# A change to a kernel

A Trainium2 kernel in Tile. Each change is traced through the code before it is run; then its result is given, and at the end why.

## The inputs

From the reference program:

~~~python
D_MODEL = 1024
BATCH = 1
SEQ = 128
DEPTH = 2
DEC_BATCH = 1
DEC_SEQ = 512
PAST_LEN = 128
GRID_W = 64
Q_BLOCK = 128
HA = 4
DA = 64
HB = 8
KVB = 2
DB = 64
HC = 8
DC = 64
NA_ROWS = 8
NA_COLS = 16
D_FF = 4 * D_MODEL
N_BRANCH = 3
ROPE_BASE = 10000.0
EPS = 1e-6
NEG = -1e30
QA = 2 * HA * DA
KA = 2 * HA * DA
VA = HA * 2 * DA
QB = HB * DB
KB = KVB * DB
VB = KVB * DB
QC = HC * DC
KC = HC * DC
VC = HC * DC
D_IN = QA + KA + VA + QB + KB + VB + QC + KC + VC + N_BRANCH * D_MODEL
SPLIT_IDX = (QA, QA + KA, QA + KA + VA, QA + KA + VA + QB, QA + KA + VA + QB + KB,
             QA + KA + VA + QB + KB + VB, QA + KA + VA + QB + KB + VB + QC,
             QA + KA + VA + QB + KB + VB + QC + KC, QA + KA + VA + QB + KB + VB + QC + KC + VC)
OUT_A = HA * 2 * DA
OUT_B = HB * DB
OUT_C = HC * DC
kernel_name = "hybrid_diffusion_parallel_mixer_step"
~~~

The reference program's inputs, by name, type and shape:

~~~text
x_prompt: float32 [1, 128, 1024]
x_sample: float32 [1, 512, 1024]
c: float32 [1, 1024]
cache_a_k: float32 [1, 2, 128, 8, 64]
cache_a_v: float32 [1, 2, 128, 4, 128]
cache_b_k: float32 [1, 2, 128, 2, 64]
cache_b_v: float32 [1, 2, 128, 2, 64]
cache_c_k: float32 [1, 2, 128, 8, 64]
cache_c_v: float32 [1, 2, 128, 8, 64]
c_ctx: float32 [1024]
w_mod: float32 [2, 1024, 6144]
b_mod: float32 [2, 6144]
g_norm1: float32 [2, 1024]
g_norm2: float32 [2, 1024]
w_in: float32 [2, 1024, 6912]
b_gate: float32 [2, 3072]
lambda_qk: float32 [2, 4, 64]
g_subln: float32 [2, 128]
g_qnorm: float32 [2, 64]
g_knorm: float32 [2, 64]
rel_bias: float32 [2, 8, 15, 31]
w_branch_a: float32 [2, 512, 1024]
w_branch_b: float32 [2, 512, 1024]
w_branch_c: float32 [2, 512, 1024]
w_out: float32 [2, 1024, 1024]
w_ff1: float32 [2, 1024, 4096]
w_ff2: float32 [2, 4096, 1024]
g_final: float32 [1024]
~~~

## The kernel

This version passes the check below. Parts that the changes do not touch are left out, as marked.

~~~python
import math
from contextlib import ExitStack
import numpy as np
import concourse.bacc as _bacc
import concourse.bass as bass
import concourse.tile as tile
from concourse import mybir
from concourse._compat import with_exitstack
F32 = mybir.dt.float32
F32R = mybir.dt.float32r
AF = mybir.ActivationFunctionType
ALU = mybir.AluOpType
AX = mybir.AxisListType
PSUM = bass.MemoryType.PSUM
DRAM = bass.MemoryType.DRAM
P = 128
DEPTH = 2
D = 1024
KT = 8
NLAT = 512
T = 640
NU = 10
UW = 384
EPS = 1e-6
NEG = -1e30
GW = 64
ROWS = 8
CW = 768
PW = 384
HALVES = ((0, 256), (256, 640))
MLP_GROUPS = (4, 4, 4, 4, 4, 4, 4, 2, 2)
EVAC = 300
SLACK = 0
FILL = 100
LAST = 2
LAM_INIT = [0.8 - 0.6 * math.exp(-0.3 * l) for l in range(DEPTH)]
def f32(ap):
    return ap.bitcast(F32)
def f32r(ap):
    return ap.bitcast(F32R)
class Plan:
    CELL = 16
    HOP = {
        "PE": {"PE": 0, "DVE": 196, "ACT": 197, "POOL": 224, "SP": 100, "X": 0},
        "DVE": {"PE": 256, "DVE": 134, "ACT": 198, "POOL": 155, "SP": 100, "X": 0},
        "ACT": {"PE": 271, "DVE": 142, "ACT": 145, "POOL": 150, "SP": 100, "X": 0},
        "POOL": {"PE": 150, "DVE": 68, "ACT": 75, "POOL": 96, "SP": 100, "X": 0},
        "X": {"PE": 0, "DVE": 0, "ACT": 0, "POOL": 0, "SP": 0, "X": 0},
        "SP": {"PE": 0, "DVE": 0, "ACT": 0, "POOL": 0, "SP": 0, "X": 0},
    }
    def __init__(self, nc):
        self.nc = nc
        self.ops = []
        self.writer = {}
        self.readers = {}
        self.bias = 0
        self.views = {}
    def view(self, pool, scratch, place, words):
        name = f"{place}_{len(self.views)}"
        ap = scratch.tile([P, words], F32, name=name)
        old = [v for v in self.views.values() if v["place"] == place]
        gate = None
        if old:
            gate = len(self.ops)
            self.ops.append(["X", 0.0, lambda R: None, set(old[-1]["used"]), 0, 0])
        self.views[ap.name] = {"place": place, "used": [], "gate": gate, "pool": pool, "words": words, "tile": None}
        return ap
    def real(self, ap):
        if not hasattr(ap, "ap"):
            return ap
        v = self.views.get(ap.name)
        if v is None:
            return ap
        if v["tile"] is None:
            v["tile"] = v["pool"].tile([P, v["words"]], F32, tag=v["place"], name=ap.name)
        r = bass.AP(v["tile"].tensor, ap.offset, ap.ap)
        return r if ap.dtype == F32 else r.bitcast(ap.dtype)
    def cells(self, ap):
# ... lines 79 to 97 left out
        where = ap.name if v is None else v["place"]
# ... lines 99 to 104 left out
        return [(where, q, x) for q in range(q0, q1 + 1) for x in cs]
    def add(self, eng, dur, fn, outs, ins, keys_out=(), keys_in=(), nbytes=0):
        i = len(self.ops)
        preds = set()
        rc, wc = list(keys_in), list(keys_out)
        for ap in list(ins) + list(outs):
            v = self.views.get(ap.name)
            if v is not None:
                v["used"].append(i)
                if v["gate"] is not None:
                    preds.add(v["gate"])
        for ap in ins:
            rc += self.cells(ap)
        for ap in outs:
            wc += self.cells(ap)
        for c in rc:
            w = self.writer.get(c)
            if w is not None:
                preds.add(w)
            self.readers.setdefault(c, []).append(i)
        for c in wc:
            w = self.writer.get(c)
            if w is not None:
                preds.add(w)
            r = self.readers.get(c)
            if r:
                preds.update(r)
                r.clear()
            self.writer[c] = i
        preds.discard(i)
        self.ops.append((eng, dur, fn, preds, nbytes, i + self.bias))
# ... lines 136 to 150 left out
        dma = 0.0
# ... lines 152 to 193 left out
    def issue(self):
        for i in self.schedule():
            self.ops[i][2](self.real)
    @staticmethod
    def free(ap):
        n = 1
        for _, c in ap.ap[1:]:
            n *= c
        return n
    def mm(self, out, lhsT, rhs, start, stop):
        n = self.free(rhs)
        if rhs.dtype == F32R:
            d = max(n, 256) / 2.4
        else:
            d = 4 * max(n, 128) / 2.4
        self.add("PE", d, lambda R: self.nc.tensor.matmul(R(out), R(lhsT), R(rhs), start=start, stop=stop), [out], [lhsT, rhs])
    def tp(self, out, in_, ident):
        self.add("PE", 55 if in_.dtype == F32R else 108, lambda R: self.nc.tensor.transpose(R(out), R(in_), ident), [out], [in_, ident])
    def act(self, out, in_, func, bias=0.0, scale=1.0, accum=None):
        d = (61 if in_.space == PSUM else 112) / 1.2 + self.free(out) / 1.2
        kw = {"bias": bias, "scale": scale}
        ins, outs = [in_], [out]
        for v in (bias, scale):
            if hasattr(v, "ap"):
                ins.append(v)
                d += 93
        if accum is not None:
            kw["accum_out"] = accum
            outs.append(accum)
            d += 93
        self.add("ACT", d, lambda R: self.nc.scalar.activation(R(out), R(in_), func, **kw), outs, ins)
    def vec(self, name, out, ins, *args, two=False, extra=(), n=None, **kw):
        n = n or max(self.free(out), max(self.free(x) for x in ins))
        d = (66 + n * (0.5 if two else 1.0)) / 0.96 + 61 * sum(hasattr(x, "ap") for x in args)
        self.add("DVE", d, lambda R: getattr(self.nc.vector, name)(R(out), *map(R, ins), *args, **kw), [out] + list(extra),
                 list(ins) + [x for x in args if hasattr(x, "ap")])
    def tt(self, out, a, b, op):
        self.vec("tensor_tensor", out, (a, b), op)
    def ts(self, out, a, s1, s2, op0, op1):
        two = a.space != PSUM and out.space != PSUM
        self.vec("tensor_scalar", out, (a,), s1, s2, op0, op1, two=two)
    def stt(self, out, a, s, b, op0, op1):
        n = self.free(out)
        d = (66 + n) / 0.96 + (61 if hasattr(s, "ap") else 0)
        self.add("DVE", d, lambda R: self.nc.vector.scalar_tensor_tensor(R(out), R(a), s, R(b), op0, op1), [out],
                 [a, b] + ([s] if hasattr(s, "ap") else []))
    def copy(self, out, a):
        self.vec("tensor_copy", out, (a,), two=a.space != PSUM)
    def red(self, out, a, axis, op, **kw):
        self.vec("tensor_reduce", out, (a,), axis, op, **kw)
    def recip(self, out, a):
        self.vec("reciprocal", out, (a,))
    def ttr(self, out, a, b, accum):
        d = (66 + self.free(out)) / 0.96
        self.add("DVE", d, lambda R: self.nc.vector.tensor_tensor_reduce(
            out=out, in0=R(a), in1=R(b), scale=1.0, scalar=0.0, op0=ALU.mult, op1=ALU.add, accum_out=accum), [out, accum], [a, b])
    def memset(self, out, v):
        self.add("POOL", 60 + self.free(out) / 1.4, lambda R: self.nc.gpsimd.memset(R(out), v), [out], [])
    def pts(self, out, a, s1, s2, op0, op1):
        d = 100 + self.free(out) * 0.913
        for s in (s1, s2):
            if hasattr(s, "ap"):
                d += 93
        self.add("POOL", d, lambda R: self.nc.gpsimd.tensor_scalar(R(out), R(a), s1, s2, op0, op1), [out],
                 [a] + [s for s in (s1, s2) if hasattr(s, "ap")])
    def ptt(self, out, a, b, op):
        n = self.free(out)
        d = 230 + 165 * n if op == ALU.pow else 100 + 2.3 * n
        self.add("POOL", d, lambda R: self.nc.gpsimd.tensor_tensor(R(out), R(a), R(b), op), [out], [a, b])
    def dma(self, out, in_, keys_out=(), keys_in=()):
        nb = 1
        for _, c in (out if out.space != DRAM else in_).ap:
            nb *= c
        self.add("SP", 60, lambda R: self.nc.sync.dma_start(R(out), R(in_)), [out], [in_], keys_out, keys_in, nbytes=4 * nb)
class Slots:
    def __init__(self, mem, base, width, n):
        self.mem, self.width = mem, width
        self.idle = [base + i * width for i in range(n)]
    def get(self, n=None):
        b = self.idle.pop(0)
        return b, self.mem[:, b:b + (n or self.width)]
    def put(self, b):
        self.idle.append(b)
class Ring:
    def __init__(self, mem, base, width, n):
        self.mem, self.base, self.width, self.n, self.i = mem, base, width, n, 0
    def get(self, n=None):
        b = self.base + (self.i % self.n) * self.width
        self.i += 1
        return self.mem[:, b:b + (n or self.width)]
class Pieces:
    def __init__(self, places):
        self.places = places
        self.idle = list(range(len(places)))
    def get(self):
        i = self.idle.pop(0)
        return i, self.places[i]
    def put(self, i):
        self.idle.append(i)
class Bump:
    def __init__(self, mem, base, top):
        self.mem, self.at, self.top = mem, base, top
    def take(self, n):
        b = self.at
        self.at += n
        assert self.at <= self.top, (self.at, self.top)
        return b
    def tile(self, n):
        b = self.take(n)
        return self.mem[:, b:b + n]
    def ring(self, width, n):
        return Ring(self.mem, self.take(width * n), width, n)
    def slots(self, width, n):
        return Slots(self.mem, self.take(width * n), width, n)
UNIT0, UNIT1A, UNIT1B = 7040, 3840, 2048
R_WORDS = 128 + 20 * PW + 16 * T + 2 * 768 + 10 * 512
F_WORDS = 53200 - R_WORDS - UNIT0 - UNIT1A - UNIT1B
@with_exitstack
def hybrid_step(ctx: ExitStack, tc: tile.TileContext, a: dict):
    nc = tc.nc
    pool = ctx.enter_context(tc.tile_pool(name="sb", bufs=1))
    ppool = ctx.enter_context(tc.tile_pool(name="ps", bufs=1, space=PSUM))
    dpool = ctx.enter_context(tc.tile_pool(name="dr", bufs=1, space=DRAM))
    mf = pool.tile([P, F_WORDS], F32, name="mf")
    mr = pool.tile([P, R_WORDS], F32R, name="mr")
    scratch_nc = _bacc.Bacc("TRN2", target_bir_lowering=False, num_devices=1)
    scratch = ctx.enter_context(tile.TileContext(scratch_nc))
    psm = ppool.tile([P, 8, 512], F32, name="psm")
    xspill = dpool.tile([KT, P, T], F32, name="xspill")
    ospill = dpool.tile([12, P, T], F32, name="ospill")
    pl = Plan(nc)
    def view(place, words):
        with scratch.tile_pool(name="names", bufs=1) as names:
            return pl.view(pool, names, place, words)
    hybrid_plan(pl, a, mf, mr, view, psm, xspill, ospill)
    with tc.manual_schedule():
        pl.issue()
    return pl
def hybrid_plan(pl, a, mf, mr, view, psm, xspill, ospill):
    mm, tp, act, tt, ts, stt = pl.mm, pl.tp, pl.act, pl.tt, pl.ts, pl.stt
    perf, perr = Bump(mf, 0, F_WORDS), Bump(mr, 0, R_WORDS)
    identf = perf.tile(P)
    identr = perr.tile(P)
    cosT = perf.tile(256).rearrange("p (t d) -> p t d", t=4)
    sinT = perf.tile(256).rearrange("p (t d) -> p t d", t=4)
    gqk = perf.tile(DEPTH * 128).rearrange("p (l s d) -> p l s d", l=DEPTH, s=2)
    bgate = perf.tile(48).rearrange("p (l d) -> p l d", l=DEPTH)
    bmod = perf.tile(96).rearrange("p (l d) -> p l d", l=DEPTH)
    gn = perf.tile(48)[:, :40].rearrange("p (n k) -> p n k", n=5)
    gsub = perf.tile(16)[:, :DEPTH]
    nlam = perf.tile(16)[:, :DEPTH]
    rmean = perf.tile(16)[:, :1]
    mhalf = perf.tile(16)
    ccol = perf.tile(16)
    mod = [perf.tile(96).rearrange("p (d i) -> p d i", i=2) for _ in range(DEPTH)]
    nA = [perf.tile(32).rearrange("p (n k i) -> p n k i", n=2, k=8) for _ in range(DEPTH)]
    small = perf.ring(16, 64)
# ... lines 351 to 353 left out
    hh = [perr.tile(T) for _ in range(KT)]
    hl = [perr.tile(T) for _ in range(KT)]
    hpairs = list(zip(hh, hl))
    rbase, fbase = perr.at, perf.at
    def fmem():
        return Bump(mf, fbase, F_WORDS)
    def rmem():
        return Bump(mr, rbase, R_WORDS)
    fb = fmem()
    xs = [fb.tile(T) for _ in range(KT)]
    accs, tmps = fb.ring(384, 2), fb.ring(384, 4)
    wms = fb.ring(D, 2)
    junk = psm[:, 6:8].rearrange("p b n -> p (b n)")
    def banks(*ids):
        return [psm[:, i] for i in ids]
    class Banks:
        def __init__(self, ids, w=1):
            self.ids, self.w, self.i = ids, w, 0
        def get(self):
            b = self.ids[self.i % len(self.ids)]
            self.i += 1
            return psm[:, b] if self.w == 1 else psm[:, b:b + self.w]
    class Stream:
        def __init__(self):
            self.n = a["w"].shape[0] * (CW // PW)
            self.made = 0
            self.pieces = {}
            self.raw = None
            self.pos = 0
            self.where = "PD"
        def make(self, upto):
            while self.made < min(upto, self.n):
                i = self.made
                j = i % (CW // PW)
                if j == 0:
                    self.raw = raws.get()
                    pl.dma(self.raw, a["w"][i // (CW // PW)])
                src = self.raw[:, j * PW:(j + 1) * PW]
                hi, lo = whis.get(), wlos.get()
                e = self.where
                if e[0] == "A":
                    act(hi, src, AF.Copy)
                else:
                    pl.pts(hi, src, 1.0, 0.0, ALU.mult, ALU.add)
                if e[1] == "P" or (e[1] == "M" and i % 2):
                    pl.ptt(lo, src, f32(hi), ALU.subtract)
                else:
                    tt(lo, src, f32(hi), ALU.subtract)
                self.pieces[i] = (hi, lo)
                self.made += 1
        def get(self, width, ahead=4):
            c = self.pos
            self.pos += width
            i, off = divmod(c, PW)
            self.make(i + 1 + ahead)
            hi, lo = self.pieces[i]
            return hi[:, off:off + width], lo[:, off:off + width]
    ws = Stream()
    pl.dma(identf, a["ident"])
    pl.dma(ccol, a["ccol"])
    for k in range(KT):
        pl.dma(xs[k], a["x"][k])
    pl.copy(identr, identf)
    pl.memset(rmean, 1.0 / D)
    pl.memset(mhalf, -0.5)
    u0 = view("U0", UNIT0)
    u1 = view("U1A", UNIT1A)
    b0 = Bump(u1, 0, UNIT1A)
    lqk = b0.tile(DEPTH * 256).rearrange("p (l s d) -> p l s d", l=DEPTH, s=4)
    lprod = b0.tile(DEPTH * 128).rearrange("p (l s d) -> p l s d", l=DEPTH, s=2)
    lsum = b0.tile(16)[:, :2 * DEPTH].rearrange("p (l s) -> p l s", l=DEPTH)
    def conditioning(m):
        scv = m[:, :2 * D].rearrange("p (i d) -> p i d", i=2)
        sct = junk
        for i in range(2):
            pl.dma(scv[:, i], a["cvec"][i].partition_broadcast(P))
            act(sct, scv[:, i], AF.Tanh, scale=0.5)
            stt(scv[:, i], sct, 1.0, scv[:, i], ALU.add, ALU.mult)
            ts(scv[:, i], scv[:, i], 0.5, 0.0, ALU.mult, ALU.add)
        return scv
    def finish(m, src, l, part):
        tt(m, src, bmod[:, l, part * 8:part * 8 + 8].unsqueeze(2).to_broadcast([P, 8, 2]), ALU.add)
        if part in (1, 4):
            w_ = part // 4
            stt(nA[l][:, w_], m, 1.0, gn[:, 2 * l + w_, :].unsqueeze(2).to_broadcast([P, 8, 2]), ALU.add, ALU.mult)
        if part == 2:
            ts(m, m, 0.5, 0.0, ALU.mult, ALU.add)
    def first_modulation(wm, row):
        sc = small.get()
        act(sc, ccol, AF.Tanh, scale=0.5)
        stt(ccol, sc, 1.0, ccol, ALU.add, ALU.mult)
        ts(ccol, ccol, 0.5, 0.0, ALU.mult, ALU.add)
        for k in range(KT):
            w = wm.get()
            pl.dma(w, a["wmod0"][k])
            for j in range(4):
                mm(psm[0:2, j], ccol[:, 2 * k:2 * k + 2], w[:, j * 512:(j + 1) * 512], k == 0, k == KT - 1)
        for j in (2, 3, 0, 1):
            dst = row[0:2, j * 512:(j + 1) * 512]
            if j % 2:
                act(dst, psm[0:2, j], AF.Copy)
            else:
                pl.copy(dst, psm[0:2, j])
        for part, b in ((1, 6), (0, 7)):
            for k in range(8):
                c = part * D + k * P
                tp(psm[:, b, 2 * k:2 * k + 2], row[0:2, c:c + P], identf[0:2, 0:2])
            finish(mod[0][:, part * 8:part * 8 + 8, :], psm[:, b, :16].rearrange("p (k i) -> p k i", i=2), 0, part)
    def modulation(wm, scv, l, parts):
        for part in parts:
            for k in range(8):
                b = part * 8 + k
                w = (wms if wm is None else wm).get()
                pl.dma(w, a["wmod"][l, b])
                for i in range(2):
                    pl.ttr(junk, w, scv[:, i], mod[l][:, b, i:i + 1])
                yield
            m = mod[l][:, part * 8:part * 8 + 8, :]
            finish(m, m, l, part)
    def run(gen, n=None):
        for _ in range(n or 1000):
            if next(gen, gen) is gen:
                break
    def lat_prompt(lo, hi):
        r = []
        if lo < NLAT:
            r.append((lo, min(hi, NLAT), 0))
        if hi > NLAT:
            r.append((max(lo, NLAT), hi, 1))
        return r
    class Norm:
        def __init__(self, half):
            self.c0, self.c1 = HALVES[half]
            self.w = self.c1 - self.c0
            self.n = 0
            self.acc, self.tmps = accs.get(self.w), tmps
            self.bank = psm[:, 4 + half]
        def add(self, xk):
            src = xk[:, self.c0:self.c1]
            if self.n == 0:
                act(self.acc, src, AF.Square)
            else:
                sq = self.tmps.get(self.w)
                act(sq, src, AF.Square)
                tt(self.acc, self.acc, sq, ALU.add)
            self.n += 1
        def rstd(self):
            n = self.w // P
            pb, R = self.bank[:, 400:400 + n], self.bank
            for i in range(n):
                mm(pb[:, i:i + 1], self.acc[:, i * P:(i + 1) * P], rmean, True, True)
            ms, rs = small.get(), small.get()
            ts(ms[:, :n], pb, 1.0, EPS, ALU.mult, ALU.add)
            pl.ptt(rs[:, :n], ms[:, :n], mhalf[:, :n], ALU.pow)
            for i in range(n):
                mm(R[:, i * P:(i + 1) * P], rs[:, i:i + 1].to_broadcast([P, P]), identf, True, True)
            return R
        def apply(self, A, m0, his, los):
            R = self.rstd()
            c0, c1 = self.c0, self.c1
            for k in range(KT):
                v = self.tmps.get(self.w)
                tt(v, R[:, :self.w], xs[k][:, c0:c1], ALU.mult)
                for d0, d1, i in lat_prompt(c0, c1):
                    u = v[:, d0 - c0:d1 - c0]
                    ts(u, u, A[:, k, i:i + 1], m0[:, k, i:i + 1], ALU.mult, ALU.add)
                act(his[k][:, c0:c1], v, AF.Copy)
                tt(los[k][:, c0:c1], v, f32(his[k][:, c0:c1]), ALU.subtract)
        def final(self):
            R = self.rstd()
            for k in range(KT):
                v = self.tmps.get(self.w)
                stt(v, xs[k][:, self.c0:self.c1], gn[:, 4, k:k + 1], R[:, :self.w], ALU.mult, ALU.mult)
                pl.dma(a["y"][k, :, self.c0:self.c1], v)
    def product(pb, rhs, halves=(0, 1), blocks=None, ahead=6):
        outs = [pb.get() for _ in halves]
        n = len(rhs)
        if blocks is None:
            blocks = []
        for k in range(n):
            if len(blocks) <= k:
                blocks.append(ws.get(P, ahead))
            wh, wl = blocks[k]
            rh, rl = rhs[k]
            for j, (w, r) in enumerate(((wh, rh), (wh, rl), (wl, rh))):
# ... lines 539 to 542 left out
    def kind(u):
        return "A" if u < 4 else ("B" if u < 6 else "C")
    zb, tz, sb1, tb_ = Banks((0, 1)), psm[:, 2], Banks((3, 4, 5)), Banks((6, 7))
    class Pairs:
        def __init__(self):
            self.i = 0
        def get(self):
            self.i += 1
            return (psm[:, 3:5], psm[:, 3:6:2], psm[:, 4:6])[(self.i - 1) % 3]
    sb2 = Pairs()
    class Phase1:
        def __init__(self):
            b, r = fmem(), rmem()
            self.hl = r.ring(768, 2)
            self.pt = r.slots(512, 10)
            self.pp = b.slots(T, 10)
            self.bias = b.tile(2048)
            self.ck, self.cv = b.tile(256), b.tile(128)
            self.zc = b.tile(UW)
            self.tmp = b.ring(320, 5)
            u0, u1a, u1b = [f32r(view(*x)) for x in (("U0", UNIT0), ("U1A", UNIT1A), ("U1B", UNIT1B))]
            self.q = [u0[:, :2560], u1a[:, :2560]]
            self.kk = [u0[:, 2560:3840], u1a[:, 2560:3840]]
            self.v = [u0[:, 3840:5376], u1b[:, :1536], u0[:, 5376:6912]]
            self.kp = [u1b[:, 1536:1792], u1b[:, 1792:2048]]
    class Unit:
        def __init__(self, l, u, ph):
            self.l, self.u, self.k, self.p = l, u, kind(u), ph
            q, kk, v, kp = ph.q[u % 2], ph.kk[u % 2], ph.v[u % 3], ph.kp[u % 2]
            self.kp = kp.rearrange("p (h k) -> p h k", h=2)
            self.qall = q.rearrange("p (f t) -> p f t", f=4)
            if self.k == "B":
                self.q = self.qall
                self.kk = kk.rearrange("p (h k) -> p h k", h=2)
                self.v = v[:, :6 * P].rearrange("p (c d) -> p c d", c=6)
            elif self.k == "A":
                self.q = q.rearrange("p (h s t) -> p h s t", h=2, s=2)
                self.kk = kk.rearrange("p (h k) -> p h k", h=2)
                self.v = v.rearrange("p (c s d) -> p c s d", c=6, s=2)
            else:
                self.q = q.rearrange("p (h s t) -> p h s t", h=2, s=2)
                self.kk = kk.rearrange("p (h k) -> p h k", h=2)
                self.v = v.rearrange("p (c h d) -> p c h d", c=6, h=2)
        def split(self, hi, lo, src):
            act(hi, src, AF.Copy)
            tt(lo, src, f32(hi), ALU.subtract)
        def cached(self):
            l, u, p = self.l, self.u, self.p
            ck = p.ck.rearrange("p (h k) -> p h k", h=2)
            cv = p.cv
            if self.k == "A":
                pl.dma(ck, a["cak"][l, u])
                pl.dma(cv, a["cav"][l, u])
                dst = self.kk[:, :, NLAT:]
                self.split(self.v[:, 4, 0], self.v[:, 4, 1], cv)
            elif self.k == "B":
                pl.dma(ck[:, 0], a["cbk"][l, u - 4])
                pl.dma(cv[:, :64], a["cbv"][l, u - 4])
                self.split(self.v[:, 4, :64], self.v[:, 4, 64:], cv[:, :64])
                self.split(self.kk[:, 0, NLAT:], self.kk[:, 1, NLAT:], ck[:, 0])
                return
            else:
                pl.dma(ck, a["cck"][l, u - 6])
                pl.dma(cv, a["ccv"][l, u - 6])
                c2 = cv.rearrange("p (h d) -> p h d", h=2)
                self.split(self.v[:, 4, :, :64], self.v[:, 4, :, 64:], c2)
                dst = self.kk[:, :, 2 * P:3 * P]
                self.bias = p.bias.rearrange("p (h j b k) -> p h j b k", h=2, j=4, b=2)
                pl.dma(self.bias, a["bias"][l, u - 6])
            act(dst, ck, AF.Copy)
            tt(dst[64:128], ck[64:128], f32(dst[64:128]), ALU.subtract)
        def project(self, W, t):
            zbank = zb.get()
            z = zbank[:, :UW]
            c = slice(t * P, (t + 1) * P)
            pl.bias = FILL
            for k in range(KT):
                wh, wl = W[k]
                mm(z, hh[k][:, c], wh, k == 0, False)
                mm(z, hh[k][:, c], wl, False, False)
                mm(z, hl[k][:, c], wh, False, k == KT - 1)
            pl.bias = -EVAC
            p, l, u = self.p, self.l, self.u
            prompt = t == 4
            nqk = 320 if self.k == "B" else 256
            nh = nqk // 64
            src = z
            if prompt:
                zc = p.zc
                if self.k == "B":
                    act(zc[:, 320:], z[:, 320:], AF.Copy)
                else:
                    act(zc, z, AF.Copy)
                src = zc
            if self.k == "B":
                sq = p.tmp.get()
                act(sq, z[:, :320], AF.Square)
                ssum = small.get()[:, :5]
                pl.red(ssum, sq.rearrange("p (h d) -> p h d", h=5), AX.X, ALU.add)
                pl.pts(ssum, ssum, 1.0 / 64, EPS, ALU.mult, ALU.add)
                pl.ptt(ssum, ssum, mhalf[:, :5], ALU.pow)
                zn = zc if prompt else p.tmp.get()
                for h in range(5):
                    stt(zn[:, h * 64:(h + 1) * 64], z[:, h * 64:(h + 1) * 64], ssum[:, h:h + 1], gqk[:, l, h // 4, :], ALU.mult, ALU.mult)
                src = zn
            vz = (zc if prompt else z)[:, (320 if self.k == "B" else 256):384]
# ... lines 649 to 654 left out
            else:
# ... lines 656 to 658 left out
                else:
                    for s0, d0, i in ((0, 64, t), (64, 0, (t + 1) % 4)):
                        s, d = slice(s0, s0 + 64), slice(d0, d0 + 64)
                        self.split(self.v[d, i, :, :64], self.v[d, i, :, 64:], vz[s])
            if prompt:
# ... lines 664 to 707 left out
            pl.bias = 0
        def scores(self, out, h, c, kcols, pr=False):
            kk = self.kp if pr else self.kk
            if self.k == "B":
                mm(out, self.q[:, h, c], kk[:, 0, kcols], True, False)
                mm(out, self.q[:, h, c], kk[:, 1, kcols], False, True)
            else:
                mm(out, self.q[:, h, 0, c], kk[:, h, kcols], True, False)
                mm(out, self.q[:, h, 1, c], kk[:, h, kcols], False, True)
        def split_T(self, tb, n=512):
            (bh, hi), (bl, lo) = self.p.pt.get(n), self.p.pt.get(n)
            self.split(hi, lo, tb[:, :n])
            return hi, lo, bh, bl
        def drop_T(self, e):
            self.p.pt.put(e[2])
            self.p.pt.put(e[3])
        def diff(self, P1, P2, sums):
            r = small.get()[:, :2]
            pl.recip(r, sums)
            tt(r[:, 1:2], r[:, 1:2], nlam[:, self.l:self.l + 1], ALU.mult)
            pl.pts(P1, P1, r[:, 0:1], 1.0, ALU.mult, ALU.mult)
            stt(P1, P2, r[:, 1:2], P1, ALU.mult, ALU.add)
        def dense_row(self, h, c, sums):
            sb = sb2.get()
            for hf in range(2):
                self.scores(sb[:, hf, :320], h, c, slice(hf * 320, (hf + 1) * 320))
            nm = small.get()[:, :1]
            pl.red(nm, sb[:, :, :320], AX.XY, ALU.max, negate=True)
            b, pt = self.p.pp.get()
            act(pt.rearrange("p (f k) -> p f k", f=2), sb[:, :, :320], AF.Exp, bias=nm, accum=sums)
            return b, pt
        def prompt_softmax(self, n, scale=True):
            sb = tb_.get()
            for m in range(n):
# ... lines 742 to 753 left out
        def prompt_T(self, pt, n):
            tb = tb_.get()
            for m in range(n):
                tp(tb[:, m * P:(m + 1) * P], pt[:, m * P:(m + 1) * P], identf)
            return self.split_T(tb, n * P)
        def out(self, i, x, c0, c1):
            pl.dma(ospill[i, :, c0:c1], x, keys_out=[("o", i, c0)])
        def jobs(self):
            if self.k == "A":
                return [self.job_A()]
            if self.k == "B":
                o = {}
                return [self.job_B(0, o), self.job_B_prompt()] + [self.job_B(m, o) for m in (1, 2, 3)]
            o = {}
            return [self.job_C(0, o), self.job_C_prompt(), self.job_C(1, o)]
        def chunks_T(self, rows):
            prs = []
            for ch in range(5):
                tb = tb_.get()
                for qt in range(4):
                    tp(tb[:, qt * P:(qt + 1) * P], rows[qt][1][:, ch * P:(ch + 1) * P], identf)
                prs.append(self.split_T(tb))
            for b, _ in rows:
                self.p.pp.put(b)
            return prs
        def job_A(self):
            p, l, u = self.p, self.l, self.u
            def pv(pairs, i):
                ob = tb_.get()[:, :256]
                n = len(pairs)
                for j, (ph, plo, vi) in enumerate(pairs):
                    vv = self.v[:, vi].rearrange("p s d -> p (s d)")
                    mm(ob, ph, vv, j == 0, False)
                    mm(ob, plo, vv, False, j == n - 1)
                act(on[:, i], ob[:, :P], AF.Copy)
                tt(on[:, i], ob[:, P:], on[:, i], ALU.add)
            D_ = []
# ... lines 791 to 829 left out
            p.pp.put(b)
        def fold(self, dst, ob):
            act(dst, ob[64:128], AF.Copy)
            tt(dst, ob[0:64], dst, ALU.add)
        def fold_head(self, o, i, half, ob):
            if i not in o:
                o[i] = self.p.pp.get(NLAT)
                self.fold(o[i][1][half * 64:half * 64 + 64], ob)
            else:
                b, x = o.pop(i)
                self.fold(x[half * 64:half * 64 + 64], ob)
                self.out(i, x, 0, NLAT)
                self.p.pp.put(b)
# ... lines 843 to 879 left out
        def job_C(self, h, o):
# ... lines 881 to 885 left out
            for qt in range(4):
# ... lines 887 to 897 left out
                pl.pts(pt, pt, s1, 1.0, ALU.mult, ALU.mult)
                rows.append((b, pt))
            yield
            prs = []
            for grp in ([(0, 0), (1, 1), (2, 2), (3, 1)], [(0, 1), (3, 2), (0, 2), (1, 2)], [(1, 0), (2, 0), (2, 1), (3, 0)]):
                tb = tb_.get()
                for i, (qt, th) in enumerate(grp):
                    tp(tb[:, i * P:(i + 1) * P], rows[qt][1][:, th * P:(th + 1) * P], identf)
                prs.append(self.split_T(tb))
            for b, _ in rows:
                p.pp.put(b)
            ob = tb_.get()
            o4 = ob.rearrange("p (q t) -> p q t", q=4)
            for s in range(2):
                mm(ob, self.v[:, 4, h], prs[0][s], s == 0, False)
            for ch, g, i0, qs in ((0, 1, 0, slice(0, 4, 3)), (1, 1, 256, slice(0, 2)), (2, 2, 0, slice(1, 3)), (3, 2, 256, slice(2, 4))):
                for s in range(2):
                    mm(o4[:, qs], self.v[:, ch, h], prs[g][s][:, i0:i0 + 256], False, ch == 3 and s == 1)
            for e in prs:
                self.drop_T(e)
            self.fold_head(o, 2 + self.u, h, ob)
            yield
        def job_C_prompt(self):
            p = self.p
            b, pt, _ = self.prompt_softmax(2)
            yield
            e = self.prompt_T(pt, 2)
            p.pp.put(b)
            ob = tb_.get()
            for m in range(2):
                c = slice(m * P, (m + 1) * P)
                mm(ob[:, c], self.v[:, 5, m], e[0][:, c], True, False)
                mm(ob[:, c], self.v[:, 5, m], e[1][:, c], False, True)
            self.drop_T(e)
            b, x = p.pp.get(P)
            for m in range(2):
                self.fold(x[m * 64:m * 64 + 64], ob[:, m * P:(m + 1) * P])
            self.out(2 + self.u, x, NLAT, T)
            p.pp.put(b)
            yield
    for t_, n_ in ((cosT, "cos"), (sinT, "sin"), (bgate, "bgate"), (bmod, "bmod"), (gn, "gn"), (gsub, "gsub"), (gqk, "gqk"), (lqk, "lqk")):
        pl.dma(t_, a[n_])
    norms = [Norm(hf) for hf in range(2)]
    for k in range(KT):
        for nm_ in norms:
            nm_.add(xs[k])
    first_modulation(Ring(u0, 0, 2 * D, 3), u1[:, UNIT1A - 2 * D:])
    ts(bgate, bgate, 0.5, 0.0, ALU.mult, ALU.add)
    tt(lprod, lqk[:, :, 0::2, :], lqk[:, :, 1::2, :], ALU.mult)
    pl.red(lsum, lprod, AX.X, ALU.add)
    act(lsum, lsum, AF.Exp)
    tt(nlam, lsum[:, :, 1], lsum[:, :, 0], ALU.subtract)
    for l in range(DEPTH):
        ts(nlam[:, l:l + 1], nlam[:, l:l + 1], 1.0, -LAM_INIT[l], ALU.mult, ALU.add)
    for nm_ in norms:
        nm_.apply(nA[0][:, 0], mod[0][:, 0:8], hh, hl)
    for l in range(DEPTH):
        last = l == DEPTH - 1
        ph = Phase1()
        ws.where = "AP"
        jobs = []
        def step(i):
            for j in (i - 2, i, i - 1):
                if 0 <= j < len(jobs):
                    next(jobs[j], None)
        n = 0
        for u in range(NU):
            un = Unit(l, u, ph)
            un.cached()
            W = [ws.get(UW, 1) for _ in range(KT)]
            for t in (0, 1, 4, 2, 3):
                un.project(W, t)
            for job in un.jobs():
                jobs.append(job)
                step(n)
                n += 1
        step(n)
        step(n + 1)
        ws.where = "PD"
        u0, u1 = view("U0", UNIT0), view("U1A", UNIT1A)
        gy = Pieces([u0[:, i * T:(i + 1) * T] for i in range(11)] + [u1[:, i * T:(i + 1) * T] for i in range(6)])
        oss = rmem().ring(T, 8)
        ub = view("U1B", UNIT1B)
        if l == 0:
            later = modulation(None, conditioning(ub), 0, (2, 3, 4, 5))
        else:
            later = iter(())
        pb = Banks((0, 1, 2, 3, 4, 5))
        ys = [None] * KT
        for b in range(3):
            og = []
            for i in range(4):
                bo, of = gy.get()
                pl.dma(of, ospill[4 * b + i], keys_in=[("o", 4 * b + i, 0), ("o", 4 * b + i, NLAT)])
                oh, ol = oss.get(), oss.get()
                pl.pts(oh, of, 1.0, 0.0, ALU.mult, ALU.add)
                tt(ol, of, f32(oh), ALU.subtract)
                gy.put(bo)
                og.append((oh, ol))
            gs = []
            for d in range(KT):
                outs = product(pb, hpairs)
                g = gy.get()
                for z, (c0, c1) in zip(outs, HALVES):
                    act(g[1][:, c0:c1], z[:, :c1 - c0], AF.Tanh, scale=0.5, bias=bgate[:, l, b * 8 + d:b * 8 + d + 1])
                gs.append(g)
                run(later, 1)
            if b == 2:
                for k in range(KT):
                    if l == 0:
                        pl.dma(xs[k], a["x"][k])
                    else:
                        pl.dma(xs[k], xspill[k], keys_in=[("x", k)])
# ... lines 1011 to 1027 left out
        norms = [Norm(hf) for hf in range(2)]
        def residual(d, hf, z, part):
            h0 = HALVES[hf][0]
            for c0, c1, i in lat_prompt(*HALVES[hf]):
                stt(xs[d][:, c0:c1], z[:, c0 - h0:c1 - h0], mod[l][:, part * 8 + d, i:i + 1], xs[d][:, c0:c1], ALU.mult, ALU.add)
        def staggered(pb, rhs, part, blks):
            for hf in range(2):
                for d in range(KT):
                    z, = product(pb, rhs, (hf,), blks[d], 3)
                    residual(d, hf, z, part)
                    norms[hf].add(xs[d])
# ... lines 1039 to 1042 left out
        for nm_ in norms:
            nm_.apply(nA[l][:, 1], mod[l][:, 24:32], hh, hl)
        u0, u1 = f32r(view("U0", UNIT0)), f32r(view("U1A", UNIT1A))
        rm = rmem()
        us_ = Pieces([u0[:, i * T:(i + 1) * T] for i in range(11)] + [u1[:, i * T:(i + 1) * T] for i in range(6)] + [rm.tile(T) for _ in range(10)])
# ... lines 1048 to 1066 left out
        def ff2(pb, us):
            for d in range(KT):
                if d % 3 == 0:
                    run(later, 1)
                for hf, z in enumerate(product(pb, [e[:2] for e in us])):
                    residual(d, hf, z, 5)
            for e in us:
                us_.put(e[2])
                us_.put(e[3])
# ... lines 1076 to 1082 left out
        norms = [Norm(hf) for hf in range(2)]
        staggered(Banks((0, 1, 2, 3)), [e[:2] for e in prevu], 5, [[] for _ in range(KT)])
        for nm_ in norms:
# ... lines 1086 to 1092 left out
def _perm():
    t = np.arange(NLAT)
    return (t % ROWS) * GW + t // ROWS
def _cat(order_blocks):
    return np.concatenate(order_blocks, axis=1)
def _kmajor(w, c0, c1):
    k = w.shape[0] // P
    return w[:, c0:c1].reshape(k, P, c1 - c0).transpose(1, 0, 2).reshape(P, -1)
def _unit_cols(u):
    r = np.arange
    if u < 4:
        return np.concatenate([u * 64 + r(64), (4 + u) * 64 + r(64), 512 + u * 64 + r(64), 512 + (4 + u) * 64 + r(64), 1024 + u * 128 + r(128)])
    if u < 6:
        v = u - 4
        return np.concatenate([1536 + v * 256 + r(256), 2048 + v * 64 + r(64), 2176 + v * 64 + r(64)])
    v = u - 6
    return np.concatenate([2304 + v * 128 + r(128), 2816 + v * 128 + r(128), 3328 + v * 128 + r(128)])
def _stream(i):
    parts = []
    for l in range(DEPTH):
        w_in = i["w_in"][l]
        for u in range(NU):
            parts.append(_kmajor(w_in[:, _unit_cols(u)], 0, UW))
        for b, n in enumerate(("w_branch_a", "w_branch_b", "w_branch_c")):
            for d in range(KT):
                c = 3840 + b * D + d * P
                parts.append(_kmajor(w_in, c, c + P))
            for d in range(KT):
                parts.append(_kmajor(i[n][l], d * P, (d + 1) * P))
        for k0, k1 in ((0, KT - LAST), (KT - LAST, KT)):
            for d in range(KT):
                parts.append(_kmajor(i["w_out"][l][k0 * P:k1 * P], d * P, (d + 1) * P))
        f0s = np.cumsum((0,) + MLP_GROUPS)
        def second(g):
            for d in range(KT):
                parts.append(_kmajor(i["w_ff2"][l][f0s[g] * P:f0s[g + 1] * P], d * P, (d + 1) * P))
        for g, n in enumerate(MLP_GROUPS):
            for f in range(f0s[g], f0s[g + 1]):
                parts.append(_kmajor(i["w_ff1"][l], f * P, (f + 1) * P))
            if g:
                second(g - 1)
        second(len(MLP_GROUPS) - 1)
    n = sum(p.shape[1] for p in parts)
    assert n % CW == 0
    w = np.empty((n // CW, P, CW), np.float32)
    flat = np.concatenate(parts, axis=1)
    w[:] = flat.reshape(P, n // CW, CW).transpose(1, 0, 2)
    return w
def _rope():
    t = np.arange(NLAT)
    col, row = t // ROWS, t % ROWS
    nf = 16
    inv = (np.float32(10000.0) ** (-np.arange(nf, dtype=np.float32) / np.float32(nf))).astype(np.float32)
    ar = (row.astype(np.float32)[:, None] * inv).astype(np.float64)
    ac = (col.astype(np.float32)[:, None] * inv).astype(np.float64)
    cos = np.concatenate([np.cos(ar), np.cos(ar), np.cos(ac), np.cos(ac)], 1)
    sin = np.concatenate([-np.sin(ar), np.sin(ar), -np.sin(ac), np.sin(ac)], 1)
    f = lambda z: np.ascontiguousarray(z.astype(np.float32).reshape(4, P, 64).transpose(1, 0, 2))
    return f(cos), f(sin)
def _bias(rel):
    L, H = rel.shape[:2]
    out = np.full((L, H, 4, P, 256), NEG, np.float32)
    for j in range(4):
# ... lines 1156 to 1161 left out
        c0 = np.clip(qc - 8, 0, GW - 16)
        ok = (k[None] >= 0) & (k[None] < NLAT) & (kc[None] >= c0[:, None]) & (kc[None] < c0[:, None] + 16)
        dr = kr[None] - qr[:, None] + 7
        dc = np.clip(kc[None] - qc[:, None] + 15, 0, 30)
        out[:, :, j] = np.where(ok, rel[:, :, dr, dc], np.float32(NEG))
    out = out.reshape(L, 4, 2, 4, P, 256).transpose(0, 1, 4, 2, 3, 5)
    return np.ascontiguousarray(out)
_OUTS = {"y": (KT, P, T), "newz": (DEPTH, NU, P, UW)}
def _layout(i):
    c = np.ascontiguousarray
    pm = _perm()
    x = np.concatenate([i["x_sample"][0][pm], i["x_prompt"][0]], 0)
    cos, sin = _rope()
    colmaj = lambda v: c(v.reshape(-1, P).T)
    a = {
        "x": c(x.T.reshape(KT, P, T)),
        "w": _stream(i),
        "wmod": c(i["w_mod"].transpose(0, 2, 1).reshape(DEPTH, 48, P, D)),
        "wmod0": c(i["w_mod"][0, :, :2 * D].reshape(KT, P, 2 * D)),
        "ccol": c(np.stack([i["c"][0], i["c_ctx"]], -1).reshape(KT, P, 2).transpose(1, 0, 2).reshape(P, 2 * KT)),
        "cvec": c(np.stack([i["c"][0], i["c_ctx"]])),
        "ident": np.eye(P, dtype=np.float32),
        "cos": cos, "sin": sin,
        "bgate": c(i["b_gate"].reshape(DEPTH, 24, P).transpose(2, 0, 1)),
        "bmod": c(i["b_mod"].reshape(DEPTH, 48, P).transpose(2, 0, 1)),
        "gn": c(np.stack([colmaj(v) for v in (i["g_norm1"][0], i["g_norm2"][0], i["g_norm1"][1], i["g_norm2"][1], i["g_final"])], 1)),
        "gsub": c(i["g_subln"].T),
        "gqk": c(np.broadcast_to(np.stack([i["g_qnorm"], i["g_knorm"]], 1)[None], (P, DEPTH, 2, 64))),
        "lqk": c(np.broadcast_to(i["lambda_qk"][None], (P, DEPTH, 4, 64))),
        "bias": _bias(i["rel_bias"]),
    }
    ak = i["cache_a_k"][0].transpose(0, 2, 3, 1)
    ak = np.stack([ak[:, 0:4], ak[:, 4:8]], 2)
    dup = lambda z: np.concatenate([z, z], -2)
# ... lines 1196 to 1198 left out
    a["cbv"] = c(i["cache_b_v"][0].transpose(0, 2, 1, 3))
    ck = dup(i["cache_c_k"][0].transpose(0, 2, 3, 1)).reshape(DEPTH, 4, 2, P, P)
    a["cck"] = c(ck.transpose(0, 1, 3, 2, 4))
    a["ccv"] = c(i["cache_c_v"][0].reshape(DEPTH, P, 4, P).transpose(0, 2, 1, 3))
    return a
def kernel(**inputs):
    from concourse.bass_utils import run_bass_kernel_spmd as _run
    arrays = _layout({n: np.asarray(v) for n, v in inputs.items()})
    nc = _bacc.Bacc("TRN2", target_bir_lowering=False, num_devices=1)
    aps = {}
    for n, v in arrays.items():
        aps[n] = nc.dram_tensor(n, v.shape, mybir.dt.from_np(v.dtype), kind="ExternalInput").ap()
    for n, s in _OUTS.items():
        aps[n] = nc.dram_tensor(n, s, F32, kind="ExternalOutput").ap()
# ... lines 1213 to 1215 left out
    c = np.ascontiguousarray
    y = r["y"].reshape(D, T).T
    ysam = np.empty((NLAT, D), np.float32)
    ysam[_perm()] = y[:NLAT]
# ... lines 1220 to 1228 left out
~~~

## The check

Each version is built for the chip and then run in the instruction-level simulator with its race detector on. The run must end, and the outputs must be finite and agree with the reference within bounds. A version can fail by a data race, a semaphore race, a deadlock, NaN or inf, wrong values, a read of memory that it has not written, or a refusal by the build. The simulator fills memory that was never written with NaN and refuses most reads of bytes that still belong to an earlier tile. Tile gives a tile its slot at its first write; tiles of one tag take their slots in the order in which the code first writes them, while other ready work may be reordered; a deadlock over slots is found when the kernel is built.

## Change 1, to the kernel above

~~~diff
--- before.py
+++ after.py
@@ -33,6 +33,7 @@
 SLACK = 0
 FILL = 100
 LAST = 2
+ORDER = (0, 1, 4, 2, 3)
 LAM_INIT = [0.8 - 0.6 * math.exp(-0.3 * l) for l in range(DEPTH)]
 def f32(ap):
     return ap.bitcast(F32)
@@ -409,16 +410,18 @@
             hi, lo = self.pieces[i]
             return hi[:, off:off + width], lo[:, off:off + width]
     ws = Stream()
+    u0 = view("U0", UNIT0)
+    u1 = view("U1A", UNIT1A)
+    b0 = Bump(view("U1B", UNIT1B), 0, UNIT1B)
+    crow = b0.tile(D)[0:2]
     pl.dma(identf, a["ident"])
+    pl.dma(crow, a["cvec"])
     pl.dma(ccol, a["ccol"])
     for k in range(KT):
         pl.dma(xs[k], a["x"][k])
     pl.copy(identr, identf)
     pl.memset(rmean, 1.0 / D)
     pl.memset(mhalf, -0.5)
-    u0 = view("U0", UNIT0)
-    u1 = view("U1A", UNIT1A)
-    b0 = Bump(u1, 0, UNIT1A)
     lqk = b0.tile(DEPTH * 256).rearrange("p (l s d) -> p l s d", l=DEPTH, s=4)
     lprod = b0.tile(DEPTH * 128).rearrange("p (l s d) -> p l s d", l=DEPTH, s=2)
     lsum = b0.tile(16)[:, :2 * DEPTH].rearrange("p (l s) -> p l s", l=DEPTH)
@@ -438,27 +441,48 @@
             stt(nA[l][:, w_], m, 1.0, gn[:, 2 * l + w_, :].unsqueeze(2).to_broadcast([P, 8, 2]), ALU.add, ALU.mult)
         if part == 2:
             ts(m, m, 0.5, 0.0, ALU.mult, ALU.add)
-    def first_modulation(wm, row):
-        sc = small.get()
-        act(sc, ccol, AF.Tanh, scale=0.5)
-        stt(ccol, sc, 1.0, ccol, ALU.add, ALU.mult)
-        ts(ccol, ccol, 0.5, 0.0, ALU.mult, ALU.add)
+    def silu(x, t):
+        act(t, x, AF.Tanh, scale=0.5)
+        stt(x, t, 1.0, x, ALU.add, ALU.mult)
+        ts(x, x, 0.5, 0.0, ALU.mult, ALU.add)
+    def first_norm(wm, m):
+        silu(ccol, small.get())
+        rows, junk = m.ring(P, 2), m.tile(D)
+        silu(crow, junk[0:2])
+        for nm_ in norms:
+            R = nm_.rstd()
+            for k in range(KT):
+                x = xs[k][:, nm_.c0:nm_.c1]
+                tt(x, R[:, :nm_.w], x, ALU.mult)
+        scv = m.tile(2 * D).rearrange("p (i d) -> p i d", i=2)
+        for i in range(2):
+            for j in range(2):
+                b = psm[:, 6 + j]
+                mm(b, identf[0:2, i:i + 1].to_broadcast([2, P]), crow[:, j * 512:(j + 1) * 512], True, True)
+                act(scv[:, i, j * 512:(j + 1) * 512], b, AF.Copy)
+        m4 = mod[0].rearrange("p (n k) i -> p n k i", n=6)
         for k in range(KT):
-            w = wm.get()
+            w, w2 = wm.get(), wm.get()
             pl.dma(w, a["wmod0"][k])
-            for j in range(4):
-                mm(psm[0:2, j], ccol[:, 2 * k:2 * k + 2], w[:, j * 512:(j + 1) * 512], k == 0, k == KT - 1)
-        for j in (2, 3, 0, 1):
-            dst = row[0:2, j * 512:(j + 1) * 512]
-            if j % 2:
-                act(dst, psm[0:2, j], AF.Copy)
-            else:
-                pl.copy(dst, psm[0:2, j])
-        for part, b in ((1, 6), (0, 7)):
-            for k in range(8):
-                c = part * D + k * P
-                tp(psm[:, b, 2 * k:2 * k + 2], row[0:2, c:c + P], identf[0:2, 0:2])
-            finish(mod[0][:, part * 8:part * 8 + 8, :], psm[:, b, :16].rearrange("p (k i) -> p k i", i=2), 0, part)
+            pl.dma(w2, a["wmod"][0, k])
+            bank = psm[:, 6 + k % 2]
+            for j in range(KT):
+                mm(bank[0:2, :P], ccol[:, 2 * j:2 * j + 2], w[:, j * P:(j + 1) * P], j == 0, j == KT - 1)
+            for i in range(2):
+                pl.ttr(junk, w2, scv[:, i], m4[:, 0, k, i:i + 1])
+            row = rows.get()[0:2]
+            act(row, bank[0:2, :P], AF.Copy)
+            tp(bank[:, 256:258], row, identf[0:2, 0:2])
+            m, A = m4[:, 0:2, k], nA[0][:, 0, k]
+            tt(m[:, 1], bank[:, 256:258], bmod[:, 0, 8 + k:9 + k].to_broadcast([P, 2]), ALU.add)
+            ts(A, m[:, 1], 1.0, gn[:, 0, k:k + 1], ALU.add, ALU.mult)
+            tt(m[:, 0], m[:, 0], bmod[:, 0, k:k + 1].to_broadcast([P, 2]), ALU.add)
+            for d0, d1, i in lat_prompt(0, T):
+                u = xs[k][:, d0:d1]
+                ts(u, u, A[:, i:i + 1], m[:, 0, i:i + 1], ALU.mult, ALU.add)
+            act(hh[k], xs[k], AF.Copy)
+            tt(hl[k], xs[k], f32(hh[k]), ALU.subtract)
+            yield k
     def modulation(wm, scv, l, parts):
         for part in parts:
             for k in range(8):
@@ -611,16 +635,21 @@
                 pl.dma(self.bias, a["bias"][l, u - 6])
             act(dst, ck, AF.Copy)
             tt(dst[64:128], ck[64:128], f32(dst[64:128]), ALU.subtract)
+        def summand(self, z, W, t, k):
+            c = slice(t * P, (t + 1) * P)
+            wh, wl = W[k]
+            mm(z, hh[k][:, c], wh, k == 0, False)
+            mm(z, hh[k][:, c], wl, False, False)
+            mm(z, hl[k][:, c], wh, False, k == KT - 1)
         def project(self, W, t):
-            zbank = zb.get()
-            z = zbank[:, :UW]
-            c = slice(t * P, (t + 1) * P)
+            z = zb.get()[:, :UW]
             pl.bias = FILL
             for k in range(KT):
-                wh, wl = W[k]
-                mm(z, hh[k][:, c], wh, k == 0, False)
-                mm(z, hh[k][:, c], wl, False, False)
-                mm(z, hl[k][:, c], wh, False, k == KT - 1)
+                self.summand(z, W, t, k)
+            pl.bias = 0
+            self.evacuate(z, t)
+        def evacuate(self, z, t):
+            c = slice(t * P, (t + 1) * P)
             pl.bias = -EVAC
             p, l, u = self.p, self.l, self.u
             prompt = t == 4
@@ -941,7 +970,6 @@
     for k in range(KT):
         for nm_ in norms:
             nm_.add(xs[k])
-    first_modulation(Ring(u0, 0, 2 * D, 3), u1[:, UNIT1A - 2 * D:])
     ts(bgate, bgate, 0.5, 0.0, ALU.mult, ALU.add)
     tt(lprod, lqk[:, :, 0::2, :], lqk[:, :, 1::2, :], ALU.mult)
     pl.red(lsum, lprod, AX.X, ALU.add)
@@ -949,8 +977,15 @@
     tt(nlam, lsum[:, :, 1], lsum[:, :, 0], ALU.subtract)
     for l in range(DEPTH):
         ts(nlam[:, l:l + 1], nlam[:, l:l + 1], 1.0, -LAM_INIT[l], ALU.mult, ALU.add)
-    for nm_ in norms:
-        nm_.apply(nA[0][:, 0], mod[0][:, 0:8], hh, hl)
+    ws.where = "AP"
+    ws.make(2)
+    first = first_norm(Ring(u0, 0, D, 6), Bump(u1, 0, UNIT1A))
+    first_z = {t: psm[:, b, :UW] for t, b in zip(ORDER, (0, 1, 3, 4, 5))}
+    W = []
+    for k in first:
+        W.append(ws.get(UW, 1))
+        for t in ORDER:
+            Unit.summand(None, first_z[t], W, t, k)
     for l in range(DEPTH):
         last = l == DEPTH - 1
         ph = Phase1()
@@ -964,9 +999,13 @@
         for u in range(NU):
             un = Unit(l, u, ph)
             un.cached()
-            W = [ws.get(UW, 1) for _ in range(KT)]
-            for t in (0, 1, 4, 2, 3):
-                un.project(W, t)
+            if l == 0 and u == 0:
+                for t in ORDER:
+                    un.evacuate(first_z[t], t)
+            else:
+                W = [ws.get(UW, 1) for _ in range(KT)]
+                for t in ORDER:
+                    un.project(W, t)
             for job in un.jobs():
                 jobs.append(job)
                 step(n)
@@ -1177,7 +1216,7 @@
         "x": c(x.T.reshape(KT, P, T)),
         "w": _stream(i),
         "wmod": c(i["w_mod"].transpose(0, 2, 1).reshape(DEPTH, 48, P, D)),
-        "wmod0": c(i["w_mod"][0, :, :2 * D].reshape(KT, P, 2 * D)),
+        "wmod0": c(i["w_mod"][0, :, D:2 * D].reshape(KT, P, KT, P).transpose(2, 1, 0, 3).reshape(KT, P, D)),
         "ccol": c(np.stack([i["c"][0], i["c_ctx"]], -1).reshape(KT, P, 2).transpose(1, 0, 2).reshape(P, 2 * KT)),
         "cvec": c(np.stack([i["c"][0], i["c_ctx"]])),
         "ident": np.eye(P, dtype=np.float32),
~~~

### Trace

1. The hunks, in diff order.
   - `ORDER` is added.
   - `lqk`/`lprod`/`lsum` move into a new first view of place U1B, which also holds the new `crow`, while U0 and U1A views are created earlier. `crow` is loaded from `a["cvec"]`.
   - `first_modulation` is replaced by `silu` and the generator `first_norm`. They use banks 4, 5 (rstd) and 6, 7, plus U0 for weights and U1A for `rows`, a new local `junk`, and `scv`. They scale `xs` in place and write `hh`/`hl`.
   - `project` is split into `summand` and `evacuate`.
   - The two old calls (`first_modulation`, `nm_.apply`) go. A loop interleaves `first_norm` with unit 0's products into banks 0, 1, 3, 4, 5.
   - Unit (0, 0) only evacuates.
   - `wmod0` becomes [8, 128, 1024].

2. Space in the three views. U1B holds 1024 + 512 + 256 + 16 = 1808 words of 2048. U1A holds 2·128 + 1024 + 2048 = 3328 of 3840. U0 holds 6·1024 = 6144 of 7040. All fit, and the views keep the old sizes.

3. Are the views handed over to Phase1 safely? `Phase1()` makes new U0, U1A and U1B views after the `first` loop has been traced. Its gate takes `set(old[-1]["used"])`, so it holds every recorded user of the first views. The U1B place now has an old view where it had none, and the gate covers that too. This closes for operations that reach memory through the recorded view and through `R`.

4. That last condition needs each helper's lambda checked, since a view AP belongs to `scratch`, built on `scratch_nc`, and only `Plan.real` turns it into a tile of the real pool.
   - `act`: `R(out), R(in_)`, with bias and scale unmapped. New calls pass only numbers there.
   - `vec`: `R(out), *map(R, ins)`, scalars unmapped. The new scalars are `A`, `m[:, 0]` and `gn` slices, all in `mf`, hence real.
   - `stt`: out, a and b mapped. `silu` passes 1.0 as the scalar.
   - `mm`: all three mapped, so `crow` and `w` are covered.
   - `tp`: `R(in_)` covers `row`, and `identf[0:2, 0:2]` is real.
   - `dma`: both mapped.
   - `ttr`: `out=out, in0=R(a), in1=R(b), ... accum_out=accum`. Here `out` is not mapped.

5. What does the new code pass as `ttr`'s out? `rows, junk = m.ring(P, 2), m.tile(D)` with `m = Bump(u1, 0, UNIT1A)`, where `u1 = view("U1A", UNIT1A)`. `junk` is therefore a slice of a scratch view. The local name hides the outer `junk = psm[:, 6:8]...`, which is a real PSUM tile. That is why `modulation` could use `ttr` with an unmapped out.
   For k = 0, `pl.ttr(junk, w2, scv[:, i], m4[:, 0, 0, i:i + 1])` emits on `nc.vector` an instruction whose output is a tensor of the scratch context. This happens for i = 0 and 1 and for every k to 7, sixteen times. The earlier `silu(crow, junk[0:2])` is fine, because `act` maps its out.

6. Could that operand still be good? The scratch tile comes from a pool opened on `scratch`, and that pool is closed at once by `with scratch.tile_pool(name="names", bufs=1)`. The real `nc` and its TileContext allocated no such tensor object; the only tile of this view in `pool` is the one kept in `v["tile"]`. The shared spelling `name=ap.name` does not put the scratch tensor into the real pool or its dependency history. A kernel instruction is thus left naming an on-chip tile without a slot in this build. Nothing printed maps it later. The expected result is an error while issuing or lowering, though the exact reaction of the builder is not printed.

7. The remaining places, briefly. The selector `identf[0:2, i:i+1].to_broadcast([2, P])` has K = 2 and picks row i of `crow` onto 128 partitions. Its output is 512 fp32, one bank.
   The scale product accumulates j = 0..7 into `bank[0:2, :P]` and stops before the transpose starts at columns 256:258. The Trainium skill's PSUM page says a `first_mm` clears bits and not data, so the finished row stays intact.

8. Banks 0, 1, 3, 4, 5 hold five open sums across k. Do rstd and the sums meet in banks 4 and 5? `first_norm` plans both rstd reads before the first yield, and the sums are added after it. `add` makes the k = 0 matmuls follow those readers where their cells overlap, and Tile also orders same-bank accesses. Each sum sits alone in its bank, so no `start` clears another group.

9. Data layout. `wmod0[k, p, j*128 + q]` is w_mod[0][j·128 + p, D + k·128 + q], which suits `ccol[:, 2j:2j+2]` as stationary. `wmod[0, k]` holds shift rows, matching part 0. `xs` is altered in place, but `pl.dma(xs[k], a["x"][k])` at b == 2, l == 0 reloads it before the residual. Values would agree. For the weight stream, eight `ws.get(UW, 1)` take pieces 0 to 7 in order, as the removed list did for unit 0.

10. Weighing. Spaces, gates, banks and layout close. The one open fault is the unmapped `out=junk` of `ttr`, met on every schedule while the kernel is issued, before any simulation. The forecast is a refusal by the build. Should the name happen to resolve to the real tile, the kernel would have little else against it.

Verdict before the run: the build refuses it (chance of passing: 13 in 100).

### Result

The version deadlocked.

~~~text
DeadlockException: Deadlock detected!
Tile U1A_1_63 (needed by I-211, InstCustomDveAnt from kernel.py::249) is waiting for a slot of internal tag 'U1A_1_names_61'.
  line 1252, in kernel: with tile.TileContext(nc) as tc:
~~~

## Trying a fix

Step 5 found this fault: `ttr` hands `out=out` over unmapped, and `first_norm` passes it `junk` from the view `U1A_1`. The message fits: tile `U1A_1_63`, of the `names` pool's tag `U1A_1_names_61`, is needed by I-211 from `kernel.py::249`. A repair has to map that output through `R`.

~~~diff
--- before.py
+++ after.py
@@ -248,5 +248,5 @@
         d = (66 + self.free(out)) / 0.96
         self.add("DVE", d, lambda R: self.nc.vector.tensor_tensor_reduce(
-            out=out, in0=R(a), in1=R(b), scale=1.0, scalar=0.0, op0=ALU.mult, op1=ALU.add, accum_out=accum), [out, accum], [a, b])
+            out=R(out), in0=R(a), in1=R(b), scale=1.0, scalar=0.0, op0=ALU.mult, op1=ALU.add, accum_out=R(accum)), [out, accum], [a, b])
     def memset(self, out, v):
         self.add("POOL", 60 + self.free(out) / 1.4, lambda R: self.nc.gpsimd.memset(R(out), v), [out], [])
~~~

`R` turns `junk` into a slice of the real U1A tile and leaves the PSUM `junk` of `modulation` and the `mod` columns as they are. Spaces, gates and operand order stay unchanged, and the U1A gate already counts these sixteen users. The remaining risk is a second fault hidden so far, such as a read of unwritten memory or an ordering of open sums in banks 4 and 5. The trace found none, so a pass is likely. Chance of passing: 87 in 100.

The patched version passed the check.

The check passed, which bears out the missing mapping; the patched version was not run on a chip. The patch cures the fault and gives up nothing of the change. `accum_out=R(accum)` was not tested alone: every printed `accum` lies in `mod`, part of `mf`, so `R` returns it as it was. The other unmapped operands, such as the scalars of `stt`, `ts` and `pts`, the bias, scale and accumulator output of `act` and the `ident` of `tp`, would need the same care if a view were passed.

## Why change 1 failed

The rule comes from the kernel's code: a view made by `Plan.view` only names a place while the kernel is planned, and an instruction may be issued on it only after `Plan.real` has swapped it for a tile of `pool`. Before the change `modulation` was the printed caller of `ttr`, and its `junk` was a slice of `psm`, a real tile that needs no swap. That the closed pool, or its belonging to the other context, is what withholds the slot is likely; the message does not say which.

On a chip. The build stops while the instructions are being ordered, so no program exists and nothing reaches a chip.

The trace in hindsight. Step 6 went wrong, and step 10 after it. Step 6 expected "an error while issuing or lowering", and step 10 made that a refusal, though step 6 itself noted that the builder's reaction was not printed. What was assumed is that a foreign tile is rejected as an operand. The printed facts pointed elsewhere: `scratch.tile(...)` makes a genuine Tile tile, a tile gets its slot at its first write, this write is issued while `tc` builds the real kernel, and the check says that a deadlock over slots is found when the kernel is built.

The case that step 10 left open, that the name resolves to the real tile, did not arise: the message shows the tile under the planning pool's tag. The counts in step 2 (1808, 3328 and 6144 words) hold. The pass of the patched version bears out step 10 in that the kernel had nothing else against it that the check finds.

To carry over. When a kernel plans on placeholder tiles and maps them to real ones at issue, check that every operand of each helper is mapped as soon as a change passes that helper a placeholder where it used to get a real tile. A missed one can appear as a slot deadlock at build.
